# Two-layer transformer: linear attention, Strassen-style FFN, gating, convolution, attention, output projection

A Trainium2 kernel in Tile, and a series of changes to it. Each change is traced through the code, then its result is given.

The kernel treats 1024 tokens as two halves of 512 and keeps most activations transposed, with features on the partitions. The fp32 operands of the large products are split into a rounded `hi` and a remainder `lo`, so that one such product becomes three TensorE matmuls accumulated in a PSUM bank. ScalarE rounds and evaluates the activation functions, VectorE and GpSimd do the elementwise work, and DMAs stream weights through `raw`, `hi` and `lo` tiles and spill intermediates to DRAM. Generators interleaved by `run_both` overlap phases, while `slot`, `temp`, `t512` and `psg` hand out SBUF slots and PSUM banks, `slot` from free lists and the others in fixed rings. Data dependences and slot reuse are ordered by the framework from the program order: a tile takes its slot at its first write and gives it up after its last access.

## The inputs

The reference program's inputs, by name, type and shape:

~~~text
x: float32 [1, 1024, 1024]
p: float32 [1, 1, 1024, 256]
ln1_g: float32 [1, 1024]
w_in: float32 [1, 1024, 3088]
w_gate_up: float32 [1, 16, 256]
b_gate: float32 [1, 256]
conv_w: float32 [1, 3, 512]
gn_g: float32 [1, 128]
w_out: float32 [1, 1024, 1024]
ln2_g: float32 [1, 1024]
w_gate_upffn: float32 [1, 1024, 5632]
w_down: float32 [1, 2816, 1024]
ln3_g: float32 [1, 1024]
w_ple_gate: float32 [1, 1024, 1024]
w_ple_proj: float32 [1, 256, 1024]
lnf_g: float32 [1024]
ln_in_g_2: float32 [1024]
ln_in_b_2: float32 [1024]
w_in_2: float32 [1, 1024, 2816]
gmlp_ln_g_2: float32 [1, 256]
gmlp_ln_b_2: float32 [1, 256]
w_spatial_2: float32 [1, 4, 128, 128]
b_spatial_2: float32 [1, 4, 128]
conv_w_2: float32 [1, 31, 256]
conv_b_2: float32 [1, 256]
conv_ln_g_2: float32 [1, 256]
conv_ln_b_2: float32 [1, 256]
attn_sink_2: float32 [1, 8]
rel_bias_2: float32 [32, 8]
w_out_2: float32 [1, 1024, 1024]
post_ln_g_2: float32 [1, 1024]
post_ln_b_2: float32 [1, 1024]
~~~

## The kernel

This version passes the check below. Parts that the changes do not touch are left out, as marked.

~~~python
import math
from contextlib import ExitStack, contextmanager
from functools import partial
import numpy as np
import concourse.bass as bass
import concourse.tile as tile
from concourse import mybir
F32 = mybir.dt.float32
F32R = mybir.dt.float32r
U32 = mybir.dt.uint32
ACTF = mybir.ActivationFunctionType
ALU = mybir.AluOpType
PSUM = bass.MemoryType.PSUM
DRAM = bass.MemoryType.DRAM
S = 1024
D = 1024
NH = 512
FFN = 2816
NF = FFN // 128
ALPHA = 2.0 ** 0.25
GLA_LEVELS = (64, 32, 16, 8, 4, 2, 1)
N_BASE = 14
WIDTH = 1088
V_COLS = (((512, 256),), ((768, 256), (1536, 16)))
KEPT = 4
DOWN = (tuple(range(NF // 2)), tuple(range(NF // 2 - 1, -1, -1)))
VEC_ROWS = ("ln1_g", "ln2_g", "ln3_g", "lnf_g", "ln_in_g_2", "ln_in_b_2", "gn_g", "conv_w",
# ... lines 28 to 56 left out
class Weights:
    RAW, SPLIT = 3, 3
    def __init__(self, nc, ctx, tc, plan, dram):
        self.nc, self.plan = nc, plan
        self.pool = ctx.enter_context(tc.tile_pool(name="wts", bufs=1))
# ... lines 62 to 65 left out
        for i, (name, _, *spec) in enumerate(plan):
            key = (name, *spec)
            if key in seen:
                t = dram.tile([128, spec[1] * spec[3]], F32, name=f"low{i}")
# ... lines 70 to 72 left out
    def load(self):
# ... lines 74 to 77 left out
        t = self.pool.tile([128, WIDTH], F32, tag=f"raw{i % self.RAW}", name=f"wr{i}")
# ... lines 79 to 88 left out
    def low_tile(self, i):
        return self.pool.tile([128, WIDTH], F32R, tag=f"lo{i % self.SPLIT}", name=f"wl{i}")
# ... lines 91 to 100 left out
    def split(self):
        i = self.n_split
        if i >= len(self.plan):
            return
        while self.n_raw <= i:
            self.load()
        self.keep()
        name, src, r0, kc, c0, m = self.plan[i]
        n = kc * m
        t = self.raw.pop(i)
        hi = self.pool.tile([128, WIDTH], F32R, tag=f"hi{i % self.SPLIT}", name=f"wh{i}")
        self.nc.scalar.activation(out=hi[:, :n], in_=t[:, :n], func=ACTF.Copy)
        self.load_low(i)
        lo = self.low.pop(i, None)
        if lo is None:
            lo = self.low_tile(i)
            self.nc.vector.tensor_tensor(out=lo[:, :n], in0=t[:, :n], in1=hi[:, :n].bitcast(F32), op=ALU.subtract)
            if i in self.kept:
                self.to_keep = i, lo[:, :n]
        self.done[i] = (hi[:, :n].rearrange("p (k m) -> p k m", k=kc), lo[:, :n].rearrange("p (k m) -> p k m", k=kc))
        self.n_split += 1
        self.load_low(i + 1)
        self.load()
# ... lines 124 to 141 left out
    def ahead(self, n=1):
        while self.n_split < min(self.n_used + n, len(self.plan)):
            self.split()
class Kernel:
    def __init__(self, tc, ctx, I, out, dbg):
        self.tc, self.nc, self.ctx, self.I, self.out, self.dbg_out = tc, tc.nc, ctx, I, out, dbg or {}
        nc = self.nc
        self.cst = ctx.enter_context(tc.tile_pool(name="cst", bufs=1))
        self.dram = ctx.enter_context(tc.tile_pool(name="scr", bufs=1, space=DRAM))
        self.wts = Weights(nc, ctx, tc, self.weight_plan(), self.dram)
        self.base = ctx.enter_context(tc.tile_pool(name="base", bufs=1))
# ... lines 153 to 155 left out
        self.tmp = ctx.enter_context(tc.tile_pool(name="tmp", bufs=1))
# ... lines 157 to 161 left out
        self.xT = self.dram.tile([2, 2, 128, 4, NH], F32, name="xT")
        self.hT = self.dram.tile([2, 2, 128, 4, NH], F32, name="hT")
        self.ppT = self.dram.tile([2, 128, 8, NH], F32, name="ppT")
        self.sT = self.dram.tile([NF, 128, 2, NH], F32, name="sT")
        self.w2s = self.dram.tile([8, 2, 128, D], F32, name="w2s")
# ... lines 167 to 169 left out
    def slot(self, shape, dtype=F32, name="sl", base=False):
        base = base or not self.free_slots[False]
        i = self.free_slots[base].pop(0)
        t = (self.base if base else self.extra).tile(shape, dtype, tag=f"s{i}", name=self.name(name))
        self.slot_of[id(t)] = (base, i, t)
        return t
    def release(self, *tiles):
        for t in tiles:
            base, i, _ = self.slot_of.pop(id(t))
            self.free_slots[base].append(i)
    @contextmanager
    def scope(self, n_extra=0):
        pool = self.tc.tile_pool
        with pool(name=self.name("ph"), bufs=1) as phase, pool(name=self.name("ex"), bufs=1) as extra:
            self.phase, self.extra = phase, extra
            self.free_slots[False] = list(range(n_extra))
            yield
            assert len(self.free_slots[False]) == n_extra
            self.free_slots[False] = []
    @contextmanager
    def banks_by(self, **banks):
        with self.tc.tile_pool(name=self.name("ps"), bufs=1, space=PSUM) as psum:
            assert sum(banks.values()) <= 8
            self.psum, self.banks = psum, banks
            yield
    def temp(self, shape, tag, bufs=1, dtype=F32, pool=None):
        k = self.n_tmp.get(tag, 0)
        self.n_tmp[tag] = k + 1
        return (pool or self.phase).tile(shape, dtype, tag=f"{tag}{k % bufs}", name=self.name(tag))
    def t512(self, dtype=F32):
        return self.temp([128, 512], "t", 6, dtype, self.tmp)
    def psg(self, tag="g"):
        k = self.n_tmp.get("ps" + tag, 0)
        self.n_tmp["ps" + tag] = k + 1
        return self.psum.tile([128, 512], F32, tag=f"{tag}{k % self.banks[tag]}", name=self.name(tag))
    def psx(self):
        return self.psg("x")
    def dbg(self, name, ap, at=None):
# ... lines 208 to 210 left out
    def weight_plan(self):
        I = self.I
        plan = []
        def add(name, r0, kc, c0, m):
            plan.append((name, I[name][0], r0, kc, c0, m))
        for hf in range(2):
# ... lines 217 to 247 left out
    def qk_cols():
        return ((256, 128), (384, 128), (0, 128), (128, 128))
# ... lines 250 to 269 left out
    def late_cols(cls):
        cols = cls.in2_cols()
        return cols[-4:] + cols[-8:-4]
    def mm3(self, ps, pairs, start=True, stop=True, more=False):
        mm = partial(self.nc.tensor.matmul, skip_group_check=True) if more else self.nc.tensor.matmul
        n = len(pairs)
        for i, ((lh, ll), (rh, rl)) in enumerate(pairs):
            mm(out=ps, lhsT=lh, rhs=rh, start=start and i == 0, stop=False)
            mm(out=ps, lhsT=lh, rhs=rl, start=False, stop=False)
            mm(out=ps, lhsT=ll, rhs=rh, start=False, stop=stop and i == n - 1)
    def gemm(self, ps, w, act, ks=None):
        wh, wl = w
        ks = range(len(act)) if ks is None else ks
        self.mm3(ps, [((wh[:, k, :], wl[:, k, :]), act[k]) for k in ks])
    def gemm_tok(self, ps, act, j, wa, wb):
        sl = slice(j * 128, (j + 1) * 128)
        self.mm3(ps, [((act[k][0][:, sl], act[k][1][:, sl]),
                       ((wa, wb)[k // 4][0][:, k % 4, :], (wa, wb)[k // 4][1][:, k % 4, :])) for k in range(8)])
    def split(self, hi, lo, src, scale=None, eng=None):
        nc = self.nc
        if scale is None:
            nc.scalar.activation(out=hi, in_=src, func=ACTF.Copy)
            (eng or nc.vector).tensor_tensor(out=lo, in0=src, in1=hi.bitcast(F32), op=ALU.subtract)
        else:
            nc.scalar.activation(out=hi, in_=src, func=ACTF.Copy, scale=scale)
            nc.vector.scalar_tensor_tensor(out=lo, in0=src, scalar=scale, in1=hi.bitcast(F32),
                                           op0=ALU.mult, op1=ALU.subtract)
# ... lines 297 to 305 left out
    def rsqrt(self, out, ps, scale, eps):
        nc = self.nc
        n = out.shape[-1]
        w = self.t512()[:, :n]
        nc.scalar.activation(out=out, in_=ps, func=ACTF.Abs_reciprocal_sqrt, scale=scale, bias=self.eps_ap(eps))
        nc.vector.tensor_scalar(out=w, in0=ps, scalar1=-0.5 * scale, scalar2=-0.5 * eps, op0=ALU.mult, op1=ALU.add)
        self.newton(out, w)
# ... lines 313 to 324 left out
    def eps_ap(self, eps):
        if eps == 0.0:
            return 0.0
        return self.eps6 if eps == 1e-6 else self.eps5
    def colsum(self, ps, src, split=False, eng=None):
        mm = self.nc.tensor.matmul
        if not split:
            mm(out=ps, lhsT=self.ones, rhs=src, start=True, stop=True)
            return
        hi, lo = self.t512(F32R), self.t512(F32R)
        self.split(hi, lo, src, eng=eng)
        mm(out=ps, lhsT=self.ones_r, rhs=hi, start=True, stop=False)
        mm(out=ps, lhsT=self.ones_r, rhs=lo, start=False, stop=True)
    def load_identity(self):
        self.ident = self.cst.tile([128, 128], F32, name="ident")
        self.nc.sync.dma_start(out=self.ident, in_=self.I["c_ident"])
    def load_constants(self):
        nc, I, cst = self.nc, self.I, self.cst
        self.ones = cst.tile([128, 128], F32, name="ones")
        nc.gpsimd.memset(self.ones, 1.0)
        self.ones_r = cst.tile([128, 128], F32R, name="ones_r")
        nc.gpsimd.tensor_copy(out=self.ones_r, in_=self.ones)
        self.eps6 = cst.tile([128, 1], F32, name="eps6")
        nc.gpsimd.memset(self.eps6, 1e-6)
        self.mhalf = cst.tile([128, 1], F32, name="mhalf")
        nc.gpsimd.memset(self.mhalf, -0.5)
        self.eps5 = cst.tile([128, 1], F32, name="eps5")
        nc.gpsimd.memset(self.eps5, 1e-5)
        self.vec = cst.tile([128, 67], F32, name="vec")
        self.vec2 = cst.tile([128, 62], F32, name="vec2")
        self.vcol, r = {}, 0
        for name in VEC_ROWS:
            self.vcol[name] = r
            r += int(np.prod(I[name].shape)) // 128
        self.load_vectors(VEC_ROWS[:1])
    def load_vectors(self, names):
        nc, I = self.nc, self.I
        rows = self.t512()
        ps = self.psx()
        c0 = self.vcol[names[0]]
        r = 0
        for name in names:
            a = I[name]
            n = int(np.prod(a.shape)) // 128
            flat = a if len(a.shape) == 1 else (a[0] if len(a.shape) == 2 else a[0].rearrange("a b -> (a b)"))
            nc.sync.dma_start(out=rows[r:r + n, 0:128], in_=flat.rearrange("(n p) -> n p", p=128))
            r += n
        nc.tensor.transpose(ps[:, 0:r], rows[0:r, 0:128], self.ident[0:r, 0:r])
        nc.vector.tensor_copy(out=self.vec[:, c0:c0 + r], in_=ps[:, 0:r])
    def load_taps(self):
        nc = self.nc
        rows = self.t512()
        ps = self.psx()
        nc.sync.dma_start(out=rows[0:62, 0:128],
                          in_=self.I["conv_w_2"][0].rearrange("a b -> (a b)").rearrange("(n p) -> n p", p=128))
        nc.tensor.transpose(ps[:, 0:62], rows[0:62, 0:128], self.ident[0:62, 0:62])
        nc.vector.tensor_copy(out=self.vec2, in_=ps[:, 0:62])
    def v(self, name, i=0):
        c = self.vcol[name] + i
        return self.vec[:, c:c + 1]
    def load_x(self, hf):
        xt, xs = [], []
        for j in range(2):
            t = self.slot([128, 2, D], F32, "x", base=True)
            for i in range(2):
                r0 = hf * NH + (2 * j + i) * 128
                self.nc.sync.dma_start(out=t[:, i, :], in_=self.I["x"][0, r0:r0 + 128, :])
                xt.append(t[:, i, :])
                if hf == 0 and len(xt) == 2:
                    self.wts.load()
            xs.append(t)
        self.x_tiles[hf] = (xt, xs)
        return xt, xs
    def norm_in(self, hf, R):
        nc = self.nc
        xt, xs = self.x_tiles.pop(hf) if hf in self.x_tiles else self.load_x(hf)
        tiles, act = self.alloc_act()
        ps = [self.psg("gx"[k // 4]) for k in range(8)] if hf == 0 else None
        order = [(j, k) for j in range(4) for k in range(8)] if hf == 0 else [(j, k) for k in range(8) for j in range(4)]
        for j, k in order:
            if hf and j == 0:
                p = self.psx()
            elif hf == 0:
                p = ps[k]
            nc.tensor.transpose(p[:, j * 128:(j + 1) * 128], xt[j][:, k * 128:(k + 1) * 128], self.ident)
            if j == 3:
                if hf == 0 and k in (0, 4):
                    self.wts.ahead(1 + k // 4)
                self.split(act[k][0], act[k][1], p, self.v("ln1_g", k))
                if hf or k == 0:
                    self.save_xT(hf, k, p)
        if hf == 0:
            for k in range(1, 8):
                self.save_xT(hf, k, ps[k])
        st = self.temp([128, 4], "st", 2)
        for j, x in enumerate(xt):
            sq = self.temp([128, 9, 128], "E", 2)[:, 0:8, :]
            nc.scalar.activation(out=sq.rearrange("p a b -> p (a b)"), in_=x, func=ACTF.Square, accum_out=st[:, j:j + 1])
        self.small_rsqrt(st, 1.0 / D, 1e-6)
        R["rc"] = st
        dg = self.t512()
        for j in range(4):
            nc.vector.tensor_scalar(out=dg[:, j * 128:(j + 1) * 128], in0=self.ident, scalar1=st[:, j:j + 1], scalar2=None,
                                    op0=ALU.mult)
        p = self.psx()
        self.colsum(p, dg)
        R["rb"] = self.temp([128, 512], "rb")
        nc.scalar.activation(out=R["rb"], in_=p, func=ACTF.Copy)
        self.release(*xs)
        return tiles, act
    def save_xT(self, hf, k, p):
        o = self.t512()
        if k % 2:
            self.nc.scalar.activation(out=o, in_=p, func=ACTF.Copy)
        else:
            self.nc.vector.tensor_copy(out=o, in_=p)
        self.nc.sync.dma_start(out=self.xT[hf, k // 4, :, k % 4, :], in_=o)
    def small_rsqrt(self, ap, scale, eps):
        nc = self.nc
        nc.vector.tensor_scalar(out=ap, in0=ap, scalar1=scale, scalar2=eps, op0=ALU.mult, op1=ALU.add)
        nc.gpsimd.tensor_tensor(out=ap, in0=ap, in1=self.mhalf.to_broadcast(list(ap.shape)), op=ALU.pow)
# ... lines 446 to 541 left out
    def gla_setup(self):
# ... lines 543 to 557 left out
        self.neg_gn = self.cst.tile([128, 1], F32, name="neg_gn")
# ... lines 559 to 564 left out
    def gla(self, hf, R):
# ... lines 566 to 568 left out
        KQ = {}
# ... lines 570 to 574 left out
        def exps(c):
# ... lines 576 to 580 left out
            for g in range(2):
                E = self.temp([128, 9, 128], "E", 2)
# ... lines 583 to 694 left out
    def load_xT(self, hf):
# ... lines 696 to 698 left out
        return h
    def square_acc(self, acc, src, first, eng=None):
        nc = self.nc
        if first:
            nc.scalar.activation(out=acc, in_=src, func=ACTF.Square)
        else:
            sq = self.t512()
            nc.scalar.activation(out=sq, in_=src, func=ACTF.Square)
            (eng or nc.gpsimd).tensor_tensor(out=acc, in0=sq, in1=acc, op=ALU.add)
    def out_proj(self, hf, R, N):
# ... lines 709 to 724 left out
        N["r"] = self.norm_factor(hf, acc)
    def norm_factor(self, hf, acc):
        ps = self.psx()
        self.colsum(ps, acc, True)
        r = self.stat[:, 2 + hf, :]
        self.rsqrt(r, ps, 1.0 / D, 1e-6)
        return r
# ... lines 732 to 753 left out
    def other_operands(self, N, A):
# ... lines 755 to 781 left out
        self.release(a22)
        yield from step("S2", s2)
        self.release(a21)
        yield from step("S4", s4)
        self.release(a11, a12)
    def ple_proj(self, pt):
        nc, W = self.nc, self.wts
        yield
        for m in range(8):
            if m % 4 == 0:
                w2 = W.get("w_ple_proj", 0, 2, m * 128, 512)
                if m == 0:
                    W.ahead()
            w = [x[:, :, m % 4 * 128:m % 4 * 128 + 128] for x in w2]
            for hf in range(2):
                ps = self.psg()
                self.gemm(ps, w, self.pT[hf])
                o = self.t512()
                nc.scalar.activation(out=o, in_=ps, func=ACTF.Copy)
                nc.sync.dma_start(out=self.ppT[hf, :, m, :], in_=o)
                yield
        self.release(*pt)
    def up_weights(self, f):
        nc, W = self.nc, self.wts
        wa, wb = W.raw_pair("w_gate_upffn", (0, 8, f * 128, 128), (0, 8, FFN + f * 128, 128))
        b11, b21, b12, b22 = wa[:, 0:512], wa[:, 512:1024], wb[:, 0:512], wb[:, 512:1024]
        if f % 2 == 0:
            tiles = [(W.pool.tile([128, WIDTH], F32R, tag=f"hi{i}", name=self.name("wh"))[:, :1024],
                      W.pool.tile([128, WIDTH], F32R, tag=f"lo{i}", name=self.name("wl"))[:, :1024]) for i in range(3)]
        else:
            if self.up_slots is None:
                self.up_slots = [self.slot([128, 2, 1024], F32R, "wo") for _ in range(3)]
            tiles = [(t[:, 0, :], t[:, 1, :]) for t in self.up_slots]
        if self.up_last is None:
            self.up_last = self.slot([128, 2, 2, 512], F32R, "w4")
        last = (self.up_last[:, f % 2, 0, :], self.up_last[:, f % 2, 1, :])
        t13 = self.temp([128, 2, 512], "sr", 2)
        t24 = self.temp([128, 2, 512], "sr", 2)
        self.split(*tiles[0], wa)
        nc.gpsimd.tensor_tensor(out=t13[:, 0, :], in0=b12, in1=b11, op=ALU.subtract)
        nc.gpsimd.tensor_tensor(out=t13[:, 1, :], in0=b22, in1=b12, op=ALU.subtract)
        nc.gpsimd.tensor_tensor(out=t24[:, 0, :], in0=b22, in1=t13[:, 0, :], op=ALU.subtract)
        self.split(*last, b22)
        self.split(*tiles[1], t13.rearrange("p a b -> p (a b)"))
        nc.gpsimd.tensor_tensor(out=t24[:, 1, :], in0=b21, in1=t24[:, 0, :], op=ALU.subtract)
        W.load()
        W.load()
        self.split(*tiles[2], t24.rearrange("p a b -> p (a b)"))
        def of(pair, i):
            return [x[:, 512 * i:512 * i + 512].rearrange("p (k m) -> p k m", k=4) for x in pair]
        return {"B11": of(tiles[0], 0), "B21": of(tiles[0], 1), "T1": of(tiles[1], 0), "T3": of(tiles[1], 1),
                "T2": of(tiles[2], 0), "T4": of(tiles[2], 1), "B22": of(last, 0)}
    def ffn_up(self, A):
        nc = self.nc
        self.up_slots = self.up_last = None
        def product(ps, a, b, more=False):
            (ah, al), (bh, bl) = A[a], B[b]
            self.mm3(ps, [((bh[:, k, :], bl[:, k, :]), (ah[:, k, :], al[:, k, :])) for k in range(4)], not more,
                     more=more)
        def copy(ps):
            t = self.t512()
            nc.scalar.activation(out=t, in_=ps, func=ACTF.Copy)
            return t
        B = self.up_weights(0)
        for f in range(NF):
            tag = "gx"[f % 2]
            X, Z, V, Y = (self.psg(tag) for _ in range(4))
            product(X, "A11", "B11")
            y1 = copy(X)
            product(Z, "S3", "T3")
            z7 = copy(Z)
            product(X, "A12", "B21", True)
            product(V, "S1", "T1")
            v5 = copy(V)
            nxt = self.up_weights(f + 1) if f + 1 < NF else None
            s1 = self.t512()
            nc.scalar.activation(out=s1, in_=X, func=ACTF.Silu)
            nc.gpsimd.tensor_tensor(out=v5, in0=v5, in1=z7, op=ALU.add)
            product(Z, "A22", "T4", True)
            product(Y, "S2", "T2")
            u2 = y1
            nc.vector.tensor_tensor(out=u2, in0=Y, in1=u2, op=ALU.add)
            s2 = z7
            nc.vector.tensor_tensor(out=s2, in0=Z, in1=u2, op=ALU.add)
            nc.scalar.activation(out=s2, in_=s2, func=ACTF.Silu)
            nc.vector.tensor_tensor(out=v5, in0=v5, in1=u2, op=ALU.add)
            product(V, "S4", "B22", True)
            nc.vector.tensor_tensor(out=v5, in0=v5, in1=s2, op=ALU.mult)
            nc.sync.dma_start(out=self.sT[f, :, 1, :], in_=v5)
            nc.vector.tensor_tensor(out=u2, in0=V, in1=u2, op=ALU.add)
            nc.vector.tensor_tensor(out=u2, in0=u2, in1=s1, op=ALU.mult)
            nc.sync.dma_start(out=self.sT[f, :, 0, :], in_=u2)
            B = nxt
            if 2 <= f < 10:
                nc.sync.dma_start(out=self.bias_scr[f - 2], in_=self.bias_row[f - 2:f - 1, :].to_broadcast([128, 512]))
        for t in A.values():
            self.release(*t)
        self.release(self.up_last, *self.up_slots)
    def ffn_down(self, N):
        nc, W = self.nc, self.wts
        kept = {}
        def chunk(k):
            if k in kept:
                return kept.pop(k)
            raw = self.temp([128, 2, NH], "sr", 2)
            nc.sync.dma_start(out=raw, in_=self.sT[k])
            s = self.slot([128, 4, NH], F32R, "s")
            self.split(s[:, 0:2, :], s[:, 2:4, :], raw)
            return s
        for hf in range(2):
            N[hf]["h"] = [self.slot([128, 4, NH], F32, "h", base=True) for _ in range(2)]
            for i in range(2):
                nc.sync.dma_start(out=N[hf]["h"][i], in_=self.hT[hf, i])
        self.stat = self.slot([128, 4, NH], F32, "stat", base=True)
        for hf in range(2):
            N[hf]["tiles"], N[hf]["act"] = [], []
        early = self.split_w2()
        for part, pairs in enumerate(DOWN):
            ps = [self.psg("gx"[i // 4]) for i in range(8)]
            nxt = [chunk(2 * pairs[0] + kk) for kk in range(2)]
            for n, j in enumerate(pairs):
                w = W.get("w_down", 256 * j, 2, part * 512, 512)
                s = nxt
                W.ahead()
                if n + 1 < len(pairs):
                    nxt = [chunk(2 * pairs[n + 1] + kk) for kk in range(2)]
                next(early, None)
                for half in range(2):
                    for kk in range(2):
                        for i in range(4 * half, 4 * half + 4):
                            m, hf = divmod(i, 2)
                            wt = [x[:, kk, m * 128:(m + 1) * 128] for x in w]
                            self.mm3(ps[i], [(wt, (s[kk][:, hf, :], s[kk][:, 2 + hf, :]))],
                                     start=n == 0 and kk == 0, stop=n == len(pairs) - 1 and kk == 1)
                for kk in range(2):
                    if part == 0 and n >= len(pairs) - KEPT:
                        kept[2 * j + kk] = s[kk]
                    else:
                        self.release(s[kk])
            for hf in range(2):
                tiles, act = self.alloc_act(4, True)
                N[hf]["tiles"] += tiles
                N[hf]["act"] += act
            for i in range(8):
                m, hf = divmod(i, 2)
                hm = N[hf]["h"][part][:, m, :]
                m += 4 * part
                nc.vector.tensor_tensor(out=hm, in0=ps[i], in1=hm, op=ALU.add)
                self.split(*N[hf]["act"][m], hm, self.v("ln3_g", m))
                self.square_acc(self.stat[:, hf, :], hm, m == 0)
        for hf in range(2):
            N[hf]["r"] = self.norm_factor(hf, self.stat[:, hf, :])
    def split_w2(self):
        nc = self.nc
        raw = self.slot([128, 2, D], F32, "w2r")
        parts = [self.slot([128, 2, D], F32R, "w2") for _ in range(2)]
        for k in range(8):
            src, dst = raw[:, k % 2, :], parts[k % 2]
            nc.sync.dma_start(out=src, in_=self.I["w_out_2"][0, k * 128:(k + 1) * 128, :])
            self.split(dst[:, 0, :], dst[:, 1, :], src)
            nc.sync.dma_start(out=self.w2s[k].rearrange("a p m -> p a m"), in_=dst.bitcast(F32))
            if k == 7:
                self.release(raw, *parts)
            yield
    def load_pT(self):
        nc = self.nc
        pt = self.slot([128, 8, 256], F32, "p")
        nc.sync.dma_start(out=pt, in_=self.I["p"][0, 0].rearrange("(j p) c -> p j c", p=128))
        self.pT = {}
        tiles = []
        for hf in range(2):
            t = self.slot([128, 4, NH], F32R, "pT")
            tiles.append(t)
            self.pT[hf] = [(t[:, k, :], t[:, 2 + k, :]) for k in range(2)]
            for k in range(2):
                ps = self.psx()
                for j in range(4):
                    nc.tensor.transpose(ps[:, j * 128:(j + 1) * 128], pt[:, 4 * hf + j, k * 128:(k + 1) * 128], self.ident)
                self.split(*self.pT[hf][k], ps)
        self.release(pt)
        return tiles
    def ple(self, hf, N):
        nc, W = self.nc, self.wts
        h, act, r = N["h"], N["act"], N["r"]
        acc_q, acc_z = self.stat[:, hf, :], self.statz[:, hf, :]
        for m in range(8):
            wg = W.get("w_ple_gate", 0, 8, m * 128, 128)
            pp = self.t512()
            nc.sync.dma_start(out=pp, in_=self.ppT[hf, :, m, :])
            pg = self.psg()
            self.gemm(pg, wg, act)
            W.ahead()
            t = self.t512()
            nc.vector.tensor_tensor(out=t, in0=pg, in1=r, op=ALU.mult)
            nc.scalar.activation(out=t, in_=t, func=ACTF.Sigmoid)
            nc.vector.tensor_tensor(out=t, in0=pp, in1=t, op=ALU.mult)
            hm = h[m // 4][:, m % 4, :]
            nc.vector.tensor_tensor(out=hm, in0=t, in1=hm, op=ALU.add)
            self.square_acc(acc_q, hm, m == 0, nc.vector)
            nc.scalar.activation(out=hm, in_=hm, func=ACTF.Copy, scale=self.v("lnf_g", m))
            if m == 0:
                nc.scalar.activation(out=acc_z, in_=hm, func=ACTF.Copy)
            else:
                nc.vector.tensor_tensor(out=acc_z, in0=hm, in1=acc_z, op=ALU.add)
            yield
        self.release(*N["tiles"])
        N["accs"] = (acc_q, acc_z)
    def norm_mid(self, hf, N):
        nc = self.nc
        h = N["h"]
        acc_q, acc_z = N["accs"]
        pz, pq = self.psx(), self.psx()
        self.colsum(pz, acc_z)
        self.colsum(pq, acc_q)
        mean = acc_z
        nc.scalar.activation(out=mean, in_=pz, func=ACTF.Copy, scale=1.0 / D)
        qs = self.stat[:, 2 + hf, :]
        nc.vector.tensor_scalar(out=qs, in0=pq, scalar1=1e-5 / D, scalar2=1e-5 * 1e-6, op0=ALU.mult, op1=ALU.add)
        acc = acc_q
        for m in range(8):
            hm = h[m // 4][:, m % 4, :]
            nc.vector.tensor_tensor(out=hm, in0=hm, in1=mean, op=ALU.subtract)
            self.square_acc(acc, hm, m == 0, nc.vector)
            yield
        pv = self.psx()
        self.colsum(pv, acc)
        nc.vector.scalar_tensor_tensor(out=qs, in0=pv, scalar=1.0 / D, in1=qs, op0=ALU.mult, op1=ALU.add)
        f = mean
        nc.scalar.activation(out=f, in_=qs, func=ACTF.Abs_reciprocal_sqrt)
        nc.vector.tensor_scalar(out=qs, in0=qs, scalar1=-0.5, scalar2=None, op0=ALU.mult)
        self.newton(f, qs)
        yield
        tiles, act = self.alloc_act(8, hf == 1)
        for m in range(8):
            hm = h[m // 4][:, m % 4, :]
            nc.vector.tensor_tensor(out=hm, in0=hm, in1=f, op=ALU.mult)
            g, b = self.v("ln_in_g_2", m), self.v("ln_in_b_2", m)
            nc.scalar.activation(out=act[m][0], in_=hm, func=ACTF.Identity, scale=g, bias=b)
            nc.scalar.activation(out=hm, in_=hm, func=ACTF.Identity, scale=g, bias=b)
            nc.vector.tensor_tensor(out=act[m][1], in0=hm, in1=act[m][0].bitcast(F32), op=ALU.subtract)
            yield
        N["tiles"], N["act"] = tiles, act
    def spill_x2(self, hf, N):
        nc = self.nc
        h = N["h"]
        for t in range(4):
            for k in range(2):
                ps = self.psx()
                for j in range(4):
                    ins = nc.tensor.transpose(ps[:, j * 128:(j + 1) * 128], h[k][:, j, t * 128:(t + 1) * 128], self.ident)
                    if j == 0:
                        self.tc.keep_in_program_order(ins)
                o = self.t512()
                nc.scalar.activation(out=o, in_=ps, func=ACTF.Copy, scale=ALPHA)
                r0 = hf * NH + t * 128
                nc.sync.dma_start(out=self.xres[r0:r0 + 128, k * 512:(k + 1) * 512], in_=o)
                yield
        self.release(*h)
    def setup2(self):
        nc, I = self.nc, self.I
        cst = self.temp
        hot = self.t512()
        nc.sync.dma_start(out=hot[0:32, :], in_=I["c_hot"])
        rb = cst([32, 8], "rb", 1, F32, self.cst)
        nc.sync.dma_start(out=rb, in_=I["rel_bias_2"])
        far = self.t512()
        nc.sync.dma_start(out=far[0:8, :], in_=I["c_far"])
        ps = self.psx()
        nc.tensor.matmul(out=ps[0:8, :], lhsT=rb, rhs=hot[0:32, :], start=True, stop=True)
        row = self.t512()
        nc.vector.tensor_tensor(out=row[0:8, :], in0=ps[0:8, :], in1=far[0:8, :], op=ALU.add)
        self.bias_row = self.dram.tile([8, 512], F32, name="bias_row")
        nc.sync.dma_start(out=self.bias_row, in_=row[0:8, :])
        scr = self.dram.tile([8, 128, 512], F32, name="bias_scr")
        self.bias_scr = scr
        self.xres = self.dram.tile([S, D], F32, name="xres")
        self.sink = cst([128, 8], "sink", 1, F32, self.cst)
        nc.sync.dma_start(out=self.sink, in_=I["attn_sink_2"].to_broadcast([128, 8]))
# ... lines 1060 to 1071 left out
    def mix2(self, N):
        nc, W, I = self.nc, self.wts, self.I
        Y = {}
# ... lines 1075 to 1167 left out
    def late_tiles(self, N):
        nc = self.nc
        for kind, c0, i in self.late_cols():
# ... lines 1171 to 1180 left out
            yield
        self.release(*N["tiles"])
    def conv31(self, ypad):
        nc = self.nc
        self.cacc = self.slot([128, 2, S], F32, "cacc")
        for j in range(31):
            for ct in range(2):
                w = self.vec2[:, 2 * j + ct:2 * j + ct + 1]
                src, acc = ypad[ct][:, j:j + S], self.cacc[:, ct, :]
                if j == 0:
                    nc.vector.tensor_scalar(out=acc, in0=src, scalar1=w, scalar2=self.v("conv_b_2", ct), op0=ALU.mult,
                                            op1=ALU.add)
                else:
                    nc.vector.scalar_tensor_tensor(out=acc, in0=src, scalar=w, in1=acc, op0=ALU.mult, op1=ALU.add)
            yield
    def conv_out(self, ypad):
        nc = self.nc
        a = self.cacc
        self.yb = self.bg
        halves = [slice(hf * NH, (hf + 1) * NH) for hf in range(2)]
        sums = []
        for sl in halves:
            s = self.t512()
            nc.vector.tensor_tensor(out=s, in0=a[:, 0, sl], in1=a[:, 1, sl], op=ALU.add)
            sums.append(self.psx())
            self.colsum(sums[-1], s, True)
        accs = []
        for sl, ps in zip(halves, sums):
            for ct in range(2):
                nc.vector.scalar_tensor_tensor(out=a[:, ct, sl], in0=ps, scalar=-1.0 / 256, in1=a[:, ct, sl],
                                               op0=ALU.mult, op1=ALU.add)
            acc = self.t512()
            for ct in range(2):
                self.square_acc(acc, a[:, ct, sl], ct == 0, nc.vector)
            accs.append(self.psx())
            self.colsum(accs[-1], acc, True)
        for sl, ps in zip(halves, accs):
            r = self.t512()
            self.rsqrt(r, ps, 1.0 / 256, 1e-5)
            for ct in range(2):
                t = self.t512()
                nc.vector.tensor_tensor(out=t, in0=a[:, ct, sl], in1=r, op=ALU.mult)
                nc.scalar.activation(out=t, in_=t, func=ACTF.Silu, scale=self.v("conv_ln_g_2", ct),
                                     bias=self.v("conv_ln_b_2", ct))
                nc.vector.tensor_tensor(out=self.yb[:, ct, sl], in0=t, in1=self.yb[:, ct, sl], op=ALU.mult)
        self.release(a, *ypad)
    def spatial_setup(self):
        nc, I = self.nc, self.I
# ... lines 1229 to 1232 left out
        self.wsT = sp[:, 768:1280].rearrange("p (a b) -> p a b", a=4)
        nc.sync.dma_start(out=self.gv[:, 0, :], in_=I["gmlp_ln_g_2"].to_broadcast([128, 256]))
        nc.sync.dma_start(out=self.gv[:, 1, :], in_=I["gmlp_ln_b_2"].to_broadcast([128, 256]))
        for h in range(4):
# ... lines 1237 to 1319 left out
    def att_values(self, c, kv, sc):
# ... lines 1321 to 1335 left out
        yc = self.temp([128, 2, 128], "yc", 6)
        gt = slice(c % 4 * 128, c % 4 * 128 + 128)
        pv = po.rearrange("p (a b t) -> p a b t", a=2, b=2)
        for par in range(2):
            r = slice(64 * par, 64 * par + 64)
            y = yc[r]
            nc.scalar.activation(out=y, in_=pv[64:128, :, par, :], func=ACTF.Copy)
# ... lines 1343 to 1345 left out
    def finish_setup(self):
        nc, I = self.nc, self.I
        post = self.slot([128, 2, D], F32, "post")
        self.post = [post[:, 0, :], post[:, 1, :]]
        nc.sync.dma_start(out=self.post[0], in_=I["post_ln_g_2"].to_broadcast([128, D]))
        nc.sync.dma_start(out=self.post[1], in_=I["post_ln_b_2"].to_broadcast([128, D]))
        self.w2 = []
        for k in range(8):
            if k < 3:
                hi = self.wts.pool.tile([128, D], F32R, tag=f"hi{k}", name=f"w2h{k}")
                lo = self.wts.pool.tile([128, D], F32R, tag=f"lo{k}", name=f"w2l{k}")
            elif k == 3:
                hi = self.wts.pool.tile([128, D], F32R, tag="raw1", name=f"w2h{k}")
                lo = self.wts.pool.tile([128, D], F32R, tag="raw2", name=f"w2l{k}")
            else:
                b = self.slot([128, 2, D], F32R, "w2")
                hi, lo = b[:, 0, :], b[:, 1, :]
            for i, t in enumerate((hi, lo)):
                nc.sync.dma_start(out=t.bitcast(F32), in_=self.w2s[k, i])
            self.w2.append((hi, lo))
    def finish(self, c, ycs):
        nc = self.nc
        tok = slice(c * 128, (c + 1) * 128)
        if c % 2:
            res = self.wts.pool.tile([128, D], F32, tag="raw0", name=self.name("res"))
        else:
            res = self.temp([128, D], "res", 1)
        nc.sync.dma_start(out=res, in_=self.xres[tok, :])
        ps = [self.psg(), self.psg()]
        for k0, nk in ((0, 4), (4, 2), (6, 2)):
            tag = "ma" if nk == 4 else "mb"
            mh = self.temp([128, nk, 128], tag + "h", 1, F32R)
            ml = self.temp([128, nk, 128], tag + "l", 1, F32R)
            if nk == 4:
                for a, src in ((0, self.ya), (2, self.yb)):
                    self.split(mh[:, a:a + 2, :], ml[:, a:a + 2, :], src[:, :, tok], eng=nc.gpsimd)
            else:
                yield
                self.split(mh, ml, ycs[2 * c + k0 // 2 - 2])
            for n in range(2):
                cl = slice(n * 512, (n + 1) * 512)
                self.mm3(ps[n], [((mh[:, k, :], ml[:, k, :]), (self.w2[k0 + k][0][:, cl], self.w2[k0 + k][1][:, cl]))
                                 for k in range(nk)], start=k0 == 0, stop=k0 == 6)
        st = self.temp([128, 16], "fst", 2)
        for n in range(2):
            cl = slice(n * 512, (n + 1) * 512)
            nc.vector.tensor_tensor(out=res[:, cl], in0=ps[n], in1=res[:, cl], op=ALU.add)
            nc.vector.bn_stats(out=st[:, 6 * n:6 * n + 6], in_=res[:, cl])
        nc.vector.bn_aggr(out=st[:, 12:14], in_=st[:, 0:12])
        self.small_rsqrt(st[:, 13:14], 1.0, 1e-5)
        for cl in ([slice(0, 512), slice(512, 1024)] if c == 7 else [slice(0, 1024)]):
            nc.vector.scalar_tensor_tensor(out=res[:, cl], in0=res[:, cl], scalar=st[:, 12:13], in1=self.post[0][:, cl],
                                           op0=ALU.subtract, op1=ALU.mult)
            nc.vector.scalar_tensor_tensor(out=res[:, cl], in0=res[:, cl], scalar=st[:, 13:14], in1=self.post[1][:, cl],
                                           op0=ALU.mult, op1=ALU.add)
            nc.sync.dma_start(out=self.out[0, tok, cl], in_=res[:, cl])
    def run(self):
        nc = self.nc
        R = [{}, {}]
        N = [{}, {}]
        with self.banks_by(g=4, x=4):
            with self.scope():
                self.load_identity()
                self.load_x(0)
                self.load_constants()
                while self.wts.n_raw < Weights.RAW:
                    self.wts.load()
                tiles, act = self.norm_in(0, R[0])
                self.load_vectors(VEC_ROWS[1:])
                self.gla_setup()
                for _ in self.proj(0, act, tiles, R[0]):
                    pass
                tiles, act = self.norm_in(1, R[1])
                gla = self.gla_all(R)
                run_both(self.proj(1, act, tiles, R[1]), gla, 29, 68, True)
                self.stat = self.slot([128, 4, NH], F32, "stat", base=True)
                run_both(self.out_proj(0, R[0], N[0]), gla, 9, 30)
            with self.scope(4):
                A = {}
                self.load_taps()
                self.setup2()
                steps = self.out_proj(1, R[1], N[1])
                next(steps)
                self.spill_h(0, N[0])
                pt = self.load_pT()
                run_both(steps, self.first_operands(N[0], A), 8, 8)
                self.spill_h(1, N[1])
                run_both(self.ple_proj(pt), self.other_operands(N, A), 18, 15)
                self.release(self.stat)
                self.ffn_up(A)
                self.ffn_down(N)
            with self.scope(5):
                self.statz = self.slot([128, 2, NH], F32, "statz", base=True)
                for _ in self.ple(0, N[0]):
                    pass
                run_both(self.ple(1, N[1]), self.norm_mid(0, N[0]), 7, 18)
                self.mix2(N)
        with self.banks_by(s=2, t=3, o=1, g=2), self.scope():
            self.load_bias()
            units = [(c, kv) for c in range(8) for kv in range(2)]
            ready = [self.att_scores(*units[0])]
            late = self.late_tiles(N[1])
            ycs = []
            fin = None
            for n, (c, kv) in enumerate(units):
                if n + 1 < len(units):
                    ready.append(self.att_scores(*units[n + 1]))
                if c < 2:
                    for _ in range(2):
                        next(late, None)
                else:
                    if n == 2 * 2:
# ... lines 1458 to 1469 left out
    def gla_all(self, R):
# ... lines 1471 to 1473 left out
        self.split_mix(R[1])
def run_both(a, b, na, nb, only_a=False):
    ia = ib = 0
    a_on = b_on = True
    while a_on or (b_on and not only_a):
        if a_on and (not b_on or ia * nb <= ib * na):
            ia += 1
            a_on = next(a, StopIteration) is not StopIteration
        else:
            ib += 1
            b_on = next(b, StopIteration) is not StopIteration
def emit(tc, I, out, dbg=None):
    with ExitStack() as ctx:
        Kernel(tc, ctx, I, out, dbg).run()
_INS = ["x", "p", "ln1_g", "w_in", "w_gate_up", "b_gate", "conv_w", "gn_g", "w_out", "ln2_g", "w_gate_upffn",
# ... lines 1489 to 1491 left out
def kernel(**inputs):
# ... lines 1493 to 1497 left out
    aps = {
        name: nc.dram_tensor(name, a.shape, mybir.dt.from_np(a.dtype), kind="ExternalInput").ap()
        for name, a in arrays.items()
    }
    out = nc.dram_tensor("result", (1, S, D), F32, kind="ExternalOutput").ap()
# ... lines 1503 to 1507 left out
~~~

## The check

Each version is built for the chip and then run in the instruction-level simulator with its race detector on. The run must end, and the outputs must be finite and agree with the reference within bounds. A version can fail by a data race (a PSUM bank conflict among them), a semaphore race, a deadlock, NaN or inf, wrong values, a read of memory that it has not written, or a refusal by the build. The simulator fills memory that was never written with NaN and refuses most reads of bytes that still belong to an earlier tile. Tile gives a tile its slot at its first write; tiles of one tag take their slots in the order in which the code first writes them, while other ready work may be reordered; a deadlock over slots is found when the kernel is built.

## Change 1, to the kernel above

~~~diff
--- before.py
+++ after.py
@@ -1372,20 +1372,30 @@
             res = self.temp([128, D], "res", 1)
         nc.sync.dma_start(out=res, in_=self.xres[tok, :])
         ps = [self.psg(), self.psg()]
+        groups = []
+        def product(n, k0, nk, mh, ml):
+            cl = slice(n * 512, (n + 1) * 512)
+            self.mm3(ps[n], [((mh[:, k, :], ml[:, k, :]), (self.w2[k0 + k][0][:, cl], self.w2[k0 + k][1][:, cl]))
+                             for k in range(nk)], start=k0 == 0, stop=k0 == 6)
         for k0, nk in ((0, 4), (4, 2), (6, 2)):
             tag = "ma" if nk == 4 else "mb"
-            mh = self.temp([128, nk, 128], tag + "h", 1, F32R)
-            ml = self.temp([128, nk, 128], tag + "l", 1, F32R)
+            if c == 7 and k0 == 6:
+                mh, ml = (self.t512(F32R)[:, 0:256].rearrange("p (k t) -> p k t", k=2) for _ in range(2))
+            else:
+                mh = self.temp([128, nk, 128], tag + "h", 1, F32R)
+                ml = self.temp([128, nk, 128], tag + "l", 1, F32R)
             if nk == 4:
                 for a, src in ((0, self.ya), (2, self.yb)):
                     self.split(mh[:, a:a + 2, :], ml[:, a:a + 2, :], src[:, :, tok], eng=nc.gpsimd)
             else:
                 yield
                 self.split(mh, ml, ycs[2 * c + k0 // 2 - 2])
-            for n in range(2):
-                cl = slice(n * 512, (n + 1) * 512)
-                self.mm3(ps[n], [((mh[:, k, :], ml[:, k, :]), (self.w2[k0 + k][0][:, cl], self.w2[k0 + k][1][:, cl]))
-                                 for k in range(nk)], start=k0 == 0, stop=k0 == 6)
+            groups.append((k0, nk, mh, ml))
+            for n in range(1 if c == 7 else 2):
+                product(n, *groups[-1])
+        if c == 7:
+            for g in groups:
+                product(1, *g)
         st = self.temp([128, 16], "fst", 2)
         for n in range(2):
             cl = slice(n * 512, (n + 1) * 512)
@@ -1438,7 +1448,7 @@
                 self.statz = self.slot([128, 2, NH], F32, "statz", base=True)
                 for _ in self.ple(0, N[0]):
                     pass
-                run_both(self.ple(1, N[1]), self.norm_mid(0, N[0]), 7, 18)
+                run_both(self.ple(1, N[1]), self.norm_mid(0, N[0]), 5, 18)
                 self.mix2(N)
         with self.banks_by(s=2, t=3, o=1, g=2), self.scope():
             self.load_bias()
~~~

For chunk 7, `finish` defers all products into `ps[1]` until those into `ps[0]` are issued, puts the last operand pair in `t512` tiles, and `run_both` interleaves `ple` and `norm_mid` 5 to 18. Two things are to be checked: whether every `mh` and `ml` in `groups` keeps its contents until the deferred products read it, and whether `norm_mid(0)` finds its slots and PSUM banks free at the new ratio.

For `c == 7` the loop leaves three entries in `groups`. The pair for `k0` 0 has the tags `mah0` and `mal0`, the pair for 4 has `mbh0` and `mbl0`, and the pair for 6 is two consecutive `t512` tiles of a ring of six. Six tiles lie under six tags, so none is overwritten before `product(1, *g)`. `ps[0]` and `ps[1]` fill one 2 KiB bank each. The Trainium skill (PSUM — Partial Sum Buffer) says that a starting matmul clears written bits in its own bank only, and each bank gets one start at `k0 == 0` and one stop at `k0 == 6`.

`norm_mid(0)` calls `alloc_act` in its tenth step. `run_both` reaches it once `ia * 18 > 9 * 5`, with three steps of `ple(1)` done; the ratio 7 gave four. `ple` takes no slot and releases `N["tiles"]` only after its eighth yield, so the free lists there are the same. `ple` draws `g` banks and `norm_mid` draws three tiles from four `x` banks, so neither waits for the other's bank.

Verdict: it passes the check.

Result: the version passed the check.

## Change 2, to the kernel above

~~~diff
--- before.py
+++ after.py
@@ -1211,10 +1211,9 @@
                                                op0=ALU.mult, op1=ALU.add)
             acc = self.t512()
             for ct in range(2):
-                self.square_acc(acc, a[:, ct, sl], ct == 0, nc.vector)
-            accs.append(self.psx())
-            self.colsum(accs[-1], acc, True)
-        for sl, ps in zip(halves, accs):
+                self.square_acc(acc, a[:, ct, sl], ct == 0)
+            ps = self.psx()
+            self.colsum(ps, acc, True)
             r = self.t512()
             self.rsqrt(r, ps, 1.0 / 256, 1e-5)
             for ct in range(2):
@@ -1351,6 +1350,8 @@
         nc.sync.dma_start(out=self.post[1], in_=I["post_ln_b_2"].to_broadcast([128, D]))
         self.w2 = []
         for k in range(8):
+            t = self.wts.pool.tile([128, D], F32, tag=f"raw{k if k < 3 else 0}", name=f"w2r{k}")
+            nc.sync.dma_start(out=t, in_=I["w_out_2"][0, k * 128:(k + 1) * 128, :])
             if k < 3:
                 hi = self.wts.pool.tile([128, D], F32R, tag=f"hi{k}", name=f"w2h{k}")
                 lo = self.wts.pool.tile([128, D], F32R, tag=f"lo{k}", name=f"w2l{k}")
@@ -1360,8 +1361,7 @@
             else:
                 b = self.slot([128, 2, D], F32R, "w2")
                 hi, lo = b[:, 0, :], b[:, 1, :]
-            for i, t in enumerate((hi, lo)):
-                nc.sync.dma_start(out=t.bitcast(F32), in_=self.w2s[k, i])
+            self.split(hi, lo, t)
             self.w2.append((hi, lo))
     def finish(self, c, ycs):
         nc = self.nc
~~~

`conv_out` merges its last two loops with the squares accumulated on GpSimd, and `finish_setup` loads `w_out_2` into `raw` tiles and splits it there instead of reading `w2s`. Two things are to be checked: whether the `raw` tags pass from each `t` to `w2h3`, `w2l3` and `res` in an order that can complete, and whether `ps`, `acc` and `r` keep their values through each merged iteration.

For `k` 0 to 2, `t` lies in `raw0`, `raw1`, `raw2`, and `self.split(hi, lo, t)` reads it into `hi{k}` and `lo{k}`. At `k == 3` the new `t` takes `raw0` after the reads of `w2r0`, `w2h3` takes `raw1` after those of `w2r1`, and `w2l3` takes `raw2` after those of `w2r2`. Those three splits need nothing from `k == 3`, and its source and two results lie under three different tags. For `k` 4 to 7, `t` takes `raw0` after the previous split, with `hi` and `lo` in a slot of their own; `res` follows `w2r7`. Each wait is for an earlier split.

`sums` holds two `x` banks before the merged loop, and each iteration asks for one more: four takes on four banks. Rebinding `ps` in the first iteration leaves `sums[1]` in the list for `zip`. `acc`, `sq`, `hi`, `lo`, `r` and `w` are six consecutive ring steps, and `acc` is last read by the `split` that fills `lo`, three steps after it. The two `t` that follow come within the unchanged run from `r`, whose product with `a` feeds them.

Verdict: it passes the check.

Result: the version passed the check.

## Change 3, to the kernel above

~~~diff
--- before.py
+++ after.py
@@ -798,7 +798,7 @@
                 self.gemm(ps, w, self.pT[hf])
                 o = self.t512()
                 nc.scalar.activation(out=o, in_=ps, func=ACTF.Copy)
-                nc.sync.dma_start(out=self.ppT[hf, :, m, :], in_=o)
+                nc.scalar.dma_start(out=self.ppT[hf, :, m, :], in_=o)
                 yield
         self.release(*pt)
     def up_weights(self, f):
@@ -835,45 +835,58 @@
         nc = self.nc
         self.up_slots = self.up_last = None
         def product(ps, a, b, more=False):
-            (ah, al), (bh, bl) = A[a], B[b]
+            (ah, al), (bh, bl) = A[a], b
             self.mm3(ps, [((bh[:, k, :], bl[:, k, :]), (ah[:, k, :], al[:, k, :])) for k in range(4)], not more,
                      more=more)
         def copy(ps):
             t = self.t512()
             nc.scalar.activation(out=t, in_=ps, func=ACTF.Copy)
             return t
-        B = self.up_weights(0)
-        for f in range(NF):
+        def begin(f, B):
             tag = "gx"[f % 2]
             X, Z, V, Y = (self.psg(tag) for _ in range(4))
-            product(X, "A11", "B11")
+            product(X, "A11", B["B11"])
             y1 = copy(X)
-            product(Z, "S3", "T3")
+            if f < 2:
+                product(X, "A12", B["B21"], True)
+            return X, Z, V, Y, y1
+        def end(f, B, banks, nxt):
+            X, Z, V, Y, y1 = banks
+            product(Z, "S3", B["T3"])
             z7 = copy(Z)
-            product(X, "A12", "B21", True)
-            product(V, "S1", "T1")
+            if f >= 2:
+                product(X, "A12", B["B21"], True)
+            product(V, "S1", B["T1"])
             v5 = copy(V)
-            nxt = self.up_weights(f + 1) if f + 1 < NF else None
+            out = nxt()
             s1 = self.t512()
             nc.scalar.activation(out=s1, in_=X, func=ACTF.Silu)
             nc.gpsimd.tensor_tensor(out=v5, in0=v5, in1=z7, op=ALU.add)
-            product(Z, "A22", "T4", True)
-            product(Y, "S2", "T2")
+            product(Z, "A22", B["T4"], True)
+            product(Y, "S2", B["T2"])
             u2 = y1
             nc.vector.tensor_tensor(out=u2, in0=Y, in1=u2, op=ALU.add)
             s2 = z7
             nc.vector.tensor_tensor(out=s2, in0=Z, in1=u2, op=ALU.add)
             nc.scalar.activation(out=s2, in_=s2, func=ACTF.Silu)
             nc.vector.tensor_tensor(out=v5, in0=v5, in1=u2, op=ALU.add)
-            product(V, "S4", "B22", True)
+            product(V, "S4", B["B22"], True)
             nc.vector.tensor_tensor(out=v5, in0=v5, in1=s2, op=ALU.mult)
             nc.sync.dma_start(out=self.sT[f, :, 1, :], in_=v5)
             nc.vector.tensor_tensor(out=u2, in0=V, in1=u2, op=ALU.add)
             nc.vector.tensor_tensor(out=u2, in0=u2, in1=s1, op=ALU.mult)
             nc.sync.dma_start(out=self.sT[f, :, 0, :], in_=u2)
-            B = nxt
             if 2 <= f < 10:
                 nc.sync.dma_start(out=self.bias_scr[f - 2], in_=self.bias_row[f - 2:f - 1, :].to_broadcast([128, 512]))
+            return out
+        B = [self.up_weights(0)]
+        first = [begin(0, B[0])]
+        B.append(self.up_weights(1))
+        first.append(begin(1, B[1]))
+        end(0, B[0], first[0], lambda: None)
+        nxt = end(1, B[1], first[1], lambda: self.up_weights(2))
+        for f in range(2, NF):
+            nxt = end(f, nxt, begin(f, nxt), lambda: self.up_weights(f + 1) if f + 1 < NF else None)
         for t in A.values():
             self.release(*t)
         self.release(self.up_last, *self.up_slots)
@@ -1034,7 +1047,7 @@
                 o = self.t512()
                 nc.scalar.activation(out=o, in_=ps, func=ACTF.Copy, scale=ALPHA)
                 r0 = hf * NH + t * 128
-                nc.sync.dma_start(out=self.xres[r0:r0 + 128, k * 512:(k + 1) * 512], in_=o)
+                nc.scalar.dma_start(out=self.xres[r0:r0 + 128, k * 512:(k + 1) * 512], in_=o)
                 yield
         self.release(*h)
     def setup2(self):
~~~

`ffn_up` is divided into `begin` and `end`, with both `begin` calls for blocks 0 and 1 issued before `end(0)`, and the `ppT` and `xres` stores move to the scalar queue. Two things are to be checked: whether `up_weights(1)` leaves the tiles that `end(0)` still reads intact, and whether each `y1` keeps its `t512` slot until its last read without blocking a later tile of that ring.

`up_weights(0)` fills `hi0` to `hi2`, `lo0` to `lo2` and half 0 of `self.up_last`. `up_weights(1)` is odd and fills `self.up_slots` and half 1. Its `t13` and `t24` retake the `sr` slots after the splits of the first call have read them. Everything that `end(0)` reads stays intact, and `up_weights(2)`, which comes back to these tags, is traced inside `end(1)`.

The `t512` ring has six slots of one buffer each. From `begin(0)` on it is taken by `y1` of block 0, `y1` of block 1, then `z7`, `v5`, `s1` of block 0, then `z7`, `v5`, `s1` of block 1. The seventh take returns to block 0's `y1`, which `end(0)` finishes. The eighth, `s1` of block 1, returns to the second: `y1` of the same block.

The Silu into `s1` thus waits until that `y1` is released. `u2 = y1` keeps it live through `nc.vector.tensor_tensor(out=u2, in0=u2, in1=s1, op=ALU.mult)` and the store after it. That multiply waits for `s1`. One slot, a holder and a waiter needing each other: the circle is closed, and the build deadlocks.

Verdict: it deadlocks.

Result: the version deadlocked.

~~~text
DeadlockException: Deadlock detected!
Tile h_775_7042 (needed by I-7044, InstDMACopy from kernel.py::907) is waiting for a slot of tag 's8' of pool 'base' (bufs=1); all of that tag's slots are held by A12_427_3860.
Tile h_776_7043 (needed by I-7045, InstDMACopy from kernel.py::907) is waiting for a slot of tag 's0' of pool 'base' (bufs=1); all of that tag's slots are held by A12_428_3861.
Tile h_777_7046 (needed by I-7048, InstDMACopy from kernel.py::907) is waiting for a slot of tag 's1' of pool 'base' (bufs=1); all of that tag's slots are held by S3_439_3992.
Tile h_778_7047 (needed by I-7049, InstDMACopy from kernel.py::907) is waiting for a slot of tag 's2' of pool 'base' (bufs=1); all of that tag's slots are held by S3_440_3993.
[cut]
~~~

## Change 4, on top of change 1

~~~diff
--- before.py
+++ after.py
@@ -399,6 +399,11 @@
         nc = self.nc
         xt, xs = self.x_tiles.pop(hf) if hf in self.x_tiles else self.load_x(hf)
         tiles, act = self.alloc_act()
+        st = self.temp([128, 4], "st", 2)
+        def square(j, x):
+            sq = self.temp([128, 9, 128], "E", 2)[:, 0:8, :]
+            return nc.scalar.activation(out=sq.rearrange("p a b -> p (a b)"), in_=x, func=ACTF.Square,
+                                        accum_out=st[:, j:j + 1])
         ps = [self.psg("gx"[k // 4]) for k in range(8)] if hf == 0 else None
         order = [(j, k) for j in range(4) for k in range(8)] if hf == 0 else [(j, k) for k in range(8) for j in range(4)]
         for j, k in order:
@@ -413,13 +418,14 @@
                 self.split(act[k][0], act[k][1], p, self.v("ln1_g", k))
                 if hf or k == 0:
                     self.save_xT(hf, k, p)
+                if hf == 0 and k == 3:
+                    self.tc.keep_in_program_order(square(3, xt[3]))
         if hf == 0:
             for k in range(1, 8):
                 self.save_xT(hf, k, ps[k])
-        st = self.temp([128, 4], "st", 2)
         for j, x in enumerate(xt):
-            sq = self.temp([128, 9, 128], "E", 2)[:, 0:8, :]
-            nc.scalar.activation(out=sq.rearrange("p a b -> p (a b)"), in_=x, func=ACTF.Square, accum_out=st[:, j:j + 1])
+            if j < 3 or hf:
+                square(j, x)
         self.small_rsqrt(st, 1.0 / D, 1e-6)
         R["rc"] = st
         dg = self.t512()
@@ -1416,8 +1422,8 @@
         with self.banks_by(g=4, x=4):
             with self.scope():
                 self.load_identity()
+                self.load_constants()
                 self.load_x(0)
-                self.load_constants()
                 while self.wts.n_raw < Weights.RAW:
                     self.wts.load()
                 tiles, act = self.norm_in(0, R[0])
~~~

For the first half, `norm_in` issues the square of `xt[3]` early, pinned by `keep_in_program_order`, with `st` allocated sooner, and `run` calls `load_constants` before `load_x(0)`. Two things are to be checked: whether the pinned square waits only on work that can finish ahead of it, and whether all four columns of `st` are written before `small_rsqrt` reads them.

The early square is traced at `j == 3`, `k == 3`. It reads `xt[3]`, which the transposes of `j == 3` for `k` 0 to 3 have read already, so the ScalarE splits ahead of it wait for the same load. It writes an `E` tile and column 3 of `st`, and `run` reaches this point through `load_identity`, `load_constants`, `load_x` and weight loads, before any other square. The splits ahead of it need `vec`, `ps[0]` to `ps[3]` and their operand tiles, and none of these needs the square's result. The moved `load_constants` needs `self.ident`, loaded one line above it, and reads nothing that `load_x` makes. The pinned instruction can therefore run in its place.

`st` is now taken before `square` is defined, once per call of `norm_in`. With `hf == 0` the early call writes column 3 and the loop, under `if j < 3 or hf:`, writes columns 0, 1 and 2. With `hf == 1` the early call is skipped and the loop writes all four. `small_rsqrt(st, 1.0 / D, 1e-6)` follows in program order and depends on all four accumulator writes. The two calls use the two `st` tags, so each `R["rc"]` has its own.

Verdict: it passes the check.

Result: the version passed the check.

## Change 5, to the kernel above

~~~diff
--- before.py
+++ after.py
@@ -798,7 +798,7 @@
                 self.gemm(ps, w, self.pT[hf])
                 o = self.t512()
                 nc.scalar.activation(out=o, in_=ps, func=ACTF.Copy)
-                nc.sync.dma_start(out=self.ppT[hf, :, m, :], in_=o)
+                nc.scalar.dma_start(out=self.ppT[hf, :, m, :], in_=o)
                 yield
         self.release(*pt)
     def up_weights(self, f):
@@ -835,45 +835,58 @@
         nc = self.nc
         self.up_slots = self.up_last = None
         def product(ps, a, b, more=False):
-            (ah, al), (bh, bl) = A[a], B[b]
+            (ah, al), (bh, bl) = A[a], b
             self.mm3(ps, [((bh[:, k, :], bl[:, k, :]), (ah[:, k, :], al[:, k, :])) for k in range(4)], not more,
                      more=more)
-        def copy(ps):
-            t = self.t512()
+        def copy(ps, t=None):
+            t = t or self.t512()
             nc.scalar.activation(out=t, in_=ps, func=ACTF.Copy)
             return t
-        B = self.up_weights(0)
-        for f in range(NF):
+        def begin(f, B):
             tag = "gx"[f % 2]
             X, Z, V, Y = (self.psg(tag) for _ in range(4))
-            product(X, "A11", "B11")
-            y1 = copy(X)
-            product(Z, "S3", "T3")
+            product(X, "A11", B["B11"])
+            y1 = copy(X, self.temp([128, 512], "y1") if f == 1 else None)
+            if f < 2:
+                product(X, "A12", B["B21"], True)
+            return X, Z, V, Y, y1
+        def end(f, B, banks, nxt):
+            X, Z, V, Y, y1 = banks
+            product(Z, "S3", B["T3"])
             z7 = copy(Z)
-            product(X, "A12", "B21", True)
-            product(V, "S1", "T1")
+            if f >= 2:
+                product(X, "A12", B["B21"], True)
+            product(V, "S1", B["T1"])
             v5 = copy(V)
-            nxt = self.up_weights(f + 1) if f + 1 < NF else None
+            out = nxt()
             s1 = self.t512()
             nc.scalar.activation(out=s1, in_=X, func=ACTF.Silu)
             nc.gpsimd.tensor_tensor(out=v5, in0=v5, in1=z7, op=ALU.add)
-            product(Z, "A22", "T4", True)
-            product(Y, "S2", "T2")
+            product(Z, "A22", B["T4"], True)
+            product(Y, "S2", B["T2"])
             u2 = y1
             nc.vector.tensor_tensor(out=u2, in0=Y, in1=u2, op=ALU.add)
             s2 = z7
             nc.vector.tensor_tensor(out=s2, in0=Z, in1=u2, op=ALU.add)
             nc.scalar.activation(out=s2, in_=s2, func=ACTF.Silu)
             nc.vector.tensor_tensor(out=v5, in0=v5, in1=u2, op=ALU.add)
-            product(V, "S4", "B22", True)
+            product(V, "S4", B["B22"], True)
             nc.vector.tensor_tensor(out=v5, in0=v5, in1=s2, op=ALU.mult)
             nc.sync.dma_start(out=self.sT[f, :, 1, :], in_=v5)
             nc.vector.tensor_tensor(out=u2, in0=V, in1=u2, op=ALU.add)
             nc.vector.tensor_tensor(out=u2, in0=u2, in1=s1, op=ALU.mult)
             nc.sync.dma_start(out=self.sT[f, :, 0, :], in_=u2)
-            B = nxt
             if 2 <= f < 10:
                 nc.sync.dma_start(out=self.bias_scr[f - 2], in_=self.bias_row[f - 2:f - 1, :].to_broadcast([128, 512]))
+            return out
+        B = [self.up_weights(0)]
+        first = [begin(0, B[0])]
+        B.append(self.up_weights(1))
+        first.append(begin(1, B[1]))
+        end(0, B[0], first[0], lambda: None)
+        nxt = end(1, B[1], first[1], lambda: self.up_weights(2))
+        for f in range(2, NF):
+            nxt = end(f, nxt, begin(f, nxt), lambda: self.up_weights(f + 1) if f + 1 < NF else None)
         for t in A.values():
             self.release(*t)
         self.release(self.up_last, *self.up_slots)
@@ -1034,7 +1047,7 @@
                 o = self.t512()
                 nc.scalar.activation(out=o, in_=ps, func=ACTF.Copy, scale=ALPHA)
                 r0 = hf * NH + t * 128
-                nc.sync.dma_start(out=self.xres[r0:r0 + 128, k * 512:(k + 1) * 512], in_=o)
+                nc.scalar.dma_start(out=self.xres[r0:r0 + 128, k * 512:(k + 1) * 512], in_=o)
                 yield
         self.release(*h)
     def setup2(self):
~~~

`ffn_up` is divided into `begin` and `end`, both `begin` calls for blocks 0 and 1 precede `end(0)`, block 1's `y1` gets its own `temp`, and the `ppT` and `xres` stores move to the scalar queue. Two things are to be checked: whether every `t512` tile in `end` can take its slot while both early blocks are open, and whether `up_weights(1)` preserves the tiles that `end(0)` reads.

The `t512` ring has six slots, and block 1's `y1` stays out of it under its own tag through `self.temp([128, 512], "y1")`. The ring is taken by `y1`, `z7`, `v5`, `s1` of block 0, then `z7`, `v5`, `s1` of block 1. The seventh take returns to block 0's `y1`, whose last access is the store of `u2` in `end(0)`; that store depends on no `t512` tile or bank of block 1. From block 2 on `begin(f, nxt)` is evaluated directly before its `end`, and each block takes four. Six places back always lies in an earlier block, whose `end` is traced in full. The two open blocks hold four `g` and four `x` banks, eight of eight, and block 2 asks for `g` after `end(0)`.

`up_weights(0)` fills `hi0` to `lo2` and half 0 of `self.up_last`; `up_weights(1)` fills `self.up_slots` and half 1. The shared `sr` tiles are read by the splits of the first call before the second retakes them. `hi0` to `lo2` are next taken in `up_weights(2)`, called within `end(1)`, after every product of `end(0)`. The products therefore read what was split for them.

Verdict: it passes the check.

Result: the version passed the check.
